# A change to a kernel

A Trainium2 kernel in Tile. Each change is traced through the code before it is run; then its result is given, and at the end why.

## The inputs

From the reference program:

~~~python
D_MODEL = 2048
BATCH = 1
SEQ = 512
DEPTH = 1
CTX_LEN = 256
GRID_W = 64
D_MIX = D_MODEL
D_GDN = D_MIX // 2
D_RWKV = D_MIX - D_GDN
GDN_HEAD = 128
GDN_HEADS = D_GDN // GDN_HEAD
RWKV_HEAD = 64
RWKV_HEADS = D_RWKV // RWKV_HEAD
CONV_K = 5
CHUNK = 64
LORA_W = 96
LORA_A = 96
EPS = 1e-6
GN_EPS = 64e-5
GDN_COLS = 4 * D_GDN + 4 * GDN_HEADS
RWKV_SHIFT_COLS = 3 * D_RWKV + 2 * LORA_W + 2 * LORA_A
RWKV_COLS = RWKV_SHIFT_COLS + D_RWKV
IN_COLS = GDN_COLS + RWKV_COLS
_first_inputs = first_inputs
_narrow_inputs = first_inputs
D_MIX_2 = D_MODEL
HEAD_DIM = 64
D_ATTN = D_MIX_2 // 2
D_CONV = D_MIX_2 - D_ATTN
N_Q_HEADS = D_ATTN // HEAD_DIM
N_KV_HEADS = 4
GQA_GROUP = N_Q_HEADS // N_KV_HEADS
D_KV = N_KV_HEADS * HEAD_DIM
WINDOW = 128
BLOCK = 128
CONV_WIDTH = 31
CONV_GROUPS = D_CONV // HEAD_DIM
N_BUCKETS = 32
MAX_DISTANCE = 128
LN_EPS = 1e-5
ALPHA = (2.0 * DEPTH) ** 0.25
BETA = (8.0 * DEPTH) ** -0.25
D_IN = sum(SPLIT_SIZES)
_first_inputs_2 = second_inputs
def setup_inputs(seed=0):
    out = dict(first_inputs(seed))
    for name, value in second_inputs(seed + 1).items():
        if name != "x":
            out[name + "_2"] = value
    return out
def setup_inputs(seed=0):
    import zlib
    import numpy as np
    out = dict(_drawn_inputs(seed))
    spreads = {}
    factors = {'sinks_2': 2.88, 'conv_b_2': 8.0}
    for name, (base, spread) in spreads.items():
        noise = np.random.default_rng([zlib.crc32(name.encode()), seed]).standard_normal(out[name].shape)
        drawn = base * np.exp(spread * noise) if base else spread * noise
        out[name] = jnp.asarray(drawn.astype(out[name].dtype))
    for name, factor in factors.items():
        out[name] = (out[name] * factor).astype(out[name].dtype)
    return out
~~~

## The kernel

This version passes the check below. Parts that the changes do not touch are left out, as marked.

~~~python
import functools
import math
from contextlib import ExitStack
import numpy as np
import concourse.bass as bass
import concourse.tile as tile
from concourse import mybir
FT = mybir.dt.float32
FR = mybir.dt.float32r
AF = mybir.ActivationFunctionType
OP = mybir.AluOpType
AX = mybir.AxisListType
PSUM = bass.MemoryType.PSUM
DRAM = bass.MemoryType.DRAM
P = 128
D = 2048
KT = 16
NX = 512
NCTX = 256
NTOK = NX + NCTX
EPS = 1e-6
NH = 8
KA = 13
def _pack(cols):
    off, pos, parts = {}, 0, []
    for name, a in cols:
        off[name] = pos
        pos += a.shape[1]
        parts.append(a)
    return np.ascontiguousarray(np.concatenate(parts, axis=1).astype(np.float32)), off
def _vec(a):
    return np.asarray(a).reshape(-1, P).T
def _pad(a, n):
    a = np.asarray(a)
    return np.concatenate([a, np.zeros((n - a.shape[0],) + a.shape[1:], a.dtype)], axis=0)
def _wtiles(w, k=D):
    kt = k // P
    n = w.shape[1] // P
    return np.ascontiguousarray(w.reshape(kt, P, n, P).transpose(2, 1, 0, 3))
VOFF = {}
def _rwkv_mask(d):
    s = np.arange(64)
    a = s[:, None] < s[None, :]
    r = (s[:, None] + s[None, :] <= 63) if d else (s[:, None] <= s[None, :])
    return np.tile(np.concatenate([a, r], axis=1), (2, 1)).astype(np.float32)
# ... lines 46 to 58 left out
class Acc:
    def __init__(self, tc):
        self.tc, self.first, self.after = tc, {}, None
    def __call__(self, out, lhsT, rhs, sync=False):
        half = out.start_partition() if callable(out.start_partition) else out.start_partition
        first = self.first.get(half)
        i = self.tc.nc.tensor.matmul(out, lhsT, rhs, start=first is None, stop=True, skip_group_check=True)
        if first is None:
            self.first[half] = i
        else:
            self.tc.add_manual_dep(i.ins, (self.after or first).ins.name, mybir.DependencyInfo(
                mybir.DependencyClass.Sync if sync else mybir.DependencyClass.NoSync, mybir.DependencyReason.DATA), reason="accumulates behind the first")
        return i
# ... lines 72 to 136 left out
    r0 = 4128
# ... lines 138 to 146 left out
        for c0 in (r0, r0 + 1024, r0 + 2048, r0 + 3456):
# ... lines 148 to 167 left out
def _mark(nc, label):
    pass
def build(tc, a, dbg=None):
    nc = tc.nc
    mark = lambda l: _mark(nc, l)
    tile_pool = functools.partial(tc.tile_pool, reuse_waits="tile")
    PE, V, S, G, SY = nc.tensor, nc.vector, nc.scalar, nc.gpsimd, nc.sync
    root = ExitStack()
    with root:
        cst = root.enter_context(tile_pool(name="cst", bufs=1))
        dram = root.enter_context(tile_pool(name="scr", bufs=1, space=DRAM))
        CO = VOFF["consts"]
        consts = cst.tile([P, a["consts"].shape[1]], FT, name="consts")
        vecs = {}
        def load_vecs(nm, pool, eng):
            vecs[nm] = pool.tile([P, a[nm].shape[1]], FT, name=nm)
            eng.dma_start(vecs[nm], a[nm])
        def cc(name, n=1):
            return consts[:, CO[name]:CO[name] + n]
        def vc(name, i=0, n=1):
            nm = next(v for v in vecs if name in VOFF[v])
            return vecs[nm][:, VOFF[nm][name] + i:VOFF[nm][name] + i + n]
        ident = cc("ident", P)
        ones = cc("ones").to_broadcast([P, P])
        y_scr = dram.tile([KT, P, NX], FT, name="y_scr")
        mh = cst.tile([P, 1], FT, name="mh")
        V.memset(mh, -0.5)
        def rsqrt_pow(out, in_, n):
            G.tensor_tensor(out, in_, mh[:in_.shape[0]].to_broadcast([in_.shape[0], n]), op=OP.pow)
        cacts = cst.tile([P, 2, KT], FT, name="cacts")
        ada = cst.tile([P, 3, KT], FT, name="ada")
        wpool = root.enter_context(tile_pool(name="w", bufs=3))
        cctx = ExitStack()
        hxp = cctx.enter_context(tile_pool(name="hx", bufs=1))
        actx = ExitStack()
        hctx = ExitStack()
        hcp = hctx.enter_context(tile_pool(name="hc", bufs=1, side="right"))
        hxh = [hxp.tile([P, NX], FR, name=f"hxh{k}") for k in range(KT)]
        hch = [hcp.tile([P, NCTX], FR, name=f"hch{k}") for k in range(KT)]
        hxl, hcl = [None] * KT, [None] * KT
        mm = [actx.enter_context(tile_pool(name="mps", bufs=2, space=PSUM))]
        def split_w(src):
            shape = list(src.shape)
            raw = wpool.tile(shape, FT, name="w_f", bufs=4)
            SY.dma_start(raw, src)
            wh = wpool.tile(shape, FR, name="w_h", bufs=2)
            wl = wpool.tile(shape, FR, name="w_l", bufs=2)
            S.activation(wh, raw, AF.Copy)
            G.tensor_tensor(wl, raw, wh, op=OP.subtract)
            return wh, wl
        lps = ExitStack()
        lp = lps.enter_context(tile_pool(name="lps", bufs=1, space=PSUM))
        with ExitStack() as ph:
            sb = ph.enter_context(tile_pool(name="n_sb", bufs=1))
# ... lines 222 to 224 left out
            th = sb.tile([P, 32], FT, name="c_th")
            cact = sb.tile([P, KT, 2], FT, name="cact")
# ... lines 227 to 234 left out
            crow = sb.tile([P, 2, D], FT, name="crow")
            junk = sb.tile([P, D], mybir.dt.bfloat16, name="n_junk")
            sjunk = sb.tile([P, D], mybir.dt.bfloat16, name="s_junk")
            for i in range(2):
                for g in range(4):
                    pc = mm[0].tile([P, 4, P], FT, name="pc", tag="mm")
# ... lines 241 to 243 left out
            xT = [hxp.tile([P, NX], FT, name=f"xT{k}", tag=f"hxl{k}") for k in range(KT)]
            cT = [hcp.tile([P, NCTX], FT, name=f"cT{k}", tag=f"hcl{k}") for k in range(KT)]
            def rows_t(t):
                xt = sb.tile([P, D], FT, name="xt", tag="big", bufs=7)
                SY.dma_start(xt, a["x"][(t - 2) * P:(t - 1) * P] if t >= 2 else a["ctx"][t * P:(t + 1) * P])
                ss = sb.tile([P, 1], FT, name="n_ss", bufs=2)
# ... lines 250 to 253 left out
                for g in range(4):
                    pt = mm[0].tile([P, 4, P], FT, name="px", tag="mm")
# ... lines 256 to 260 left out
            mod = sb.tile([P, 2, KT, 2], FT, name="mod")
            bg = sb.tile([P, KT], FT, name="bg")
            V.tensor_scalar(bg, vc("b_ada", KT, KT), 1.0, None, op0=OP.add)
            lx = [lp.tile([P, NX], FT, name=f"lx{i}") for i in range(4)]
            lc = [lp.tile([P, 2, NCTX], FT, name=f"lc{i}") for i in range(2)]
            lca = [Acc(tc), Acc(tc)]
            def dots(t, out):
                wt = sb.tile([P, D], FT, name="wt", tag="big", bufs=7)
                SY.dma_start(wt, a["w_ada_t"][t])
                for i in range(2):
                    V.scalar_tensor_tensor(junk, wt, 1.0, crow[:, i, :], op0=OP.mult, op1=OP.mult, accum_out=out[:, i:i + 1])
            def mod_dots(kt):
                dots(kt, mod[:, 1, kt])
                V.tensor_scalar(mod[:, 1, kt, :], mod[:, 1, kt, :], bg[:, kt:kt + 1], vc("norm_g", kt), op0=OP.add, op1=OP.mult)
                if kt % 4 == 3:
                    dots(KT + kt // 4, mod[:, 0, kt])
                    V.tensor_scalar(mod[:, 0, kt, :], mod[:, 0, kt, :], vc("b_ada", kt), None, op0=OP.add)
            def shift_cols(b):
                pa = mm[0].tile([2, NX], FT, name="pa", tag="mm")
                for q in range(4):
                    wk = sb.tile([P, 4, 384], FT, name="wk", tag="big", bufs=7, padded_shape=[P, 4, 512])
# ... lines 282 to 288 left out
                ar = sb.tile([2, NX], FT, name="ar")
                V.tensor_copy(ar[:, :384], pa[:, :384])
                pt = mm[0].tile([P, 3, 2], FT, name="pt", tag="mm")
# ... lines 292 to 294 left out
            for kt in range(KT):
# ... lines 296 to 300 left out
                for i, (src, hi, lo, pool, n) in enumerate(((xT, hxh, hxl, hxp, NX), (cT, hch, hcl, hcp, NCTX))):
                    hf = sb.tile([P, n], FT, name=f"hf{i}", bufs=2)
# ... lines 303 to 305 left out
                    lo[kt] = pool.tile([P, n], FR, name=f"h{nm}l{kt}", tag=f"h{nm}l{kt}")
# ... lines 307 to 311 left out
        lora_scr = dram.tile([2, 2, 96, NTOK], FT, name="lora_scr")
        def in_proj(wt, x=True, ctx=True, pace=ExitStack):
            px = mm[0].tile([P, NX], FT, name="mm") if x else None
            pc = mm[0].tile([P, NX], FT, name="mm") if ctx else None
# ... lines 316 to 325 left out
            return px, pc
        def shift_ranges(first, half_at):
            if not half_at:
                return [(0, P, first)]
            r = [(0, half_at, 0)]
            s0 = half_at
            while s0 < P:
                step = 32 if s0 % 64 else 64
                r.append((s0, s0 + step, 1))
                s0 += step
            return r
# ... lines 337 to 356 left out
        omu = cst.tile([P, 28], FT, name="omu")
# ... lines 358 to 360 left out
        gk = gsb.enter_context(tile_pool(name="gk", bufs=1))
        consts_a = gk.tile([P, a["consts_a"].shape[1]], FT, name="consts_a")
        S.dma_start(consts_a, a["consts_a"])
        load_vecs("vecs_a", gk, S)
        ga = gsb.enter_context(tile_pool(name="ga", bufs=1))
        gtmp = ExitStack()
        gp = gtmp.enter_context(tile_pool(name="g0", bufs=1))
        gates = gp.tile([P, 6, 32], FT, name="gates")
        for i in range(4):
            px, pc = lx[i], lc[i // 2][:, i % 2]
            m = vc("mu", 24 + i)
            dst = ga.tile([96, NTOK], FT, name="lo", tag="t3", bufs=4)
# ... lines 373 to 377 left out
            if i == 0:
                graw = ga.tile([P, NTOK], FT, name="graw", tag="t3", bufs=4)
# ... lines 380 to 382 left out
        gps = gsb.enter_context(tile_pool(name="gps", bufs=2, space=PSUM))
        pg = gps.tile([P, 6, 32], FT, name="pg", tag="g")
# ... lines 385 to 388 left out
        def gt(name, pool=None):
            return (pool or gp).tile([P, 6, 2, 8], FT, name=name)
# ... lines 391 to 394 left out
        V.tensor_tensor(su, su, sx, op=OP.min)
        S.activation(su, su, AF.Exp)
        V.tensor_scalar(sv, su, 2.0, None, op0=OP.add)
        V.reciprocal(sv, sv)
        V.tensor_tensor(su, su, sv, op=OP.mult)
        V.tensor_tensor(sv, su, su, op=OP.mult)
# ... lines 401 to 403 left out
        V.scalar_tensor_tensor(sw, sw, 1.0, su, op0=OP.add, op1=OP.mult)
        V.tensor_scalar(sw, sw, 2.0, None, op0=OP.mult)
        V.scalar_tensor_tensor(sx, sx, 0.0, sw, op0=OP.max, op1=OP.add)
        alog = gp.tile([P, 16], FT, name="alog")
# ... lines 408 to 413 left out
        V.tensor_scalar(beta, beta, 0.5, 0.5, op0=OP.mult, op1=OP.add)
        NR = 6
        rst = gp.tile([8, NTOK], FT, name="rst")
# ... lines 417 to 420 left out
        for d in range(2):
            rows = gp.tile([8, NR, NTOK], FT, name=f"rows{d}")
            for g0 in range(0, 6, 4):
                n = min(4, 6 - g0)
                pr = gps.tile([8, 4, P], FT, name="pr", tag="g")
# ... lines 426 to 432 left out
            tot = gp.tile([8, 12, 4], FT, name="tot")
# ... lines 434 to 443 left out
            E = r4[:, 3]
# ... lines 445 to 454 left out
            for r in range(NR):
                pr = gps.tile([P, 6, 8], FT, name="prt", tag="g")
# ... lines 457 to 464 left out
        gp = gsb.enter_context(tile_pool(name="g1", bufs=1))
        bstate = gsb.enter_context(tile_pool(name="g2", bufs=1))
        cps = gsb.enter_context(tile_pool(name="cps", bufs=2, space=PSUM))
        DG = bstate.tile([P, 32, 32], FT, name="DG")
        G.memset(DG, 0.0)
        PW = NTOK + 6
        def gdn_head(h):
            mark(f"g{h} inproj")
            ws = {}
            for i, nm in enumerate(("k", "v", "q", "z")):
                ws[nm] = in_proj(a["w_in"][4 * h + i], ctx=nm in "kv")
                px, pc = ws[nm]
                if nm == "z":
                    zt = ga.tile([P, NX], FT, name="zt", tag="z", bufs=2)
                    zth = ga.tile([P, NX], FT, name="zth", tag="t3", bufs=4)
# ... lines 480 to 482 left out
                raw = ga.tile([P, PW], FT, name="raw", tag="t3", bufs=4)
# ... lines 484 to 495 left out
                acc = ga.tile([P, PW], FT, name="acc", tag="t3", bufs=4)
# ... lines 497 to 499 left out
                th = ga.tile([P, PW], FT, name="th", tag="t3", bufs=4)
                S.activation(th[:, :n], acc[:, :n], AF.Tanh, scale=0.5)
                ws[nm] = (acc, th)
                if nm == "k":
                    KQ = ga.tile([P, 1280], FT, name="KQ", bufs=2)
# ... lines 505 to 508 left out
                elif nm == "v":
                    V2 = ga.tile([P, PW], FT, name="V2", tag="t3", bufs=4)
# ... lines 511 to 518 left out
            pss = gps.tile([P, 10], FT, name="pss", tag="g")
            for c0, src in ((0, kc2), (2, kqx[:, :, 0]), (6, kqx[:, :, 1])):
                n = src.shape[1]
                sq = gp.tile([P, 4, P], FT, name="sq")
# ... lines 523 to 526 left out
            ssv = gp.tile([P, 10], FT, name="ssv", bufs=2)
            rn = gp.tile([P, 10], FT, name="rn", bufs=2)
            V.tensor_scalar(ssv, pss, 4 * EPS, None, op0=OP.add)
            rsqrt_pow(rn, ssv, 10)
            nkh = gp.tile([P, 6], FT, name="nkh", bufs=2)
            V.scalar_tensor_tensor(nkh, ssv[:, :6], 0.5, rn[:, :6], op0=OP.mult, op1=OP.mult)
            rk2 = gp.tile([P, 6], FT, name="rk2", bufs=2)
            V.tensor_tensor(rk2, rn[:, :6], rn[:, :6], op=OP.mult)
            bb = gp.tile([P, 6, 2], FT, name="bb", bufs=2)
            V.tensor_tensor(bb, beta[:, :, :, h], rk2.rearrange("p (c o) -> p c o", o=1).to_broadcast([P, 6, 2]), op=OP.mult)
            nb = gp.tile([P, 6, 2], FT, name="nb", bufs=2)
            V.tensor_scalar(nb, bb, -1.0, None, op0=OP.mult)
            be = gp.tile([P, 6, 2], FT, name="be", bufs=2)
            V.tensor_tensor(be, bb, etl[:, :, :, h], op=OP.mult)
            Kt = gp.tile([P, 6, P], FT, name="Kt", bufs=2)
            nkV = gp.tile([P, 6, P], FT, name="nkV", bufs=2)
            for c0, n in ((0, 4), (4, 2)):
                pt = gps.tile([P, 4, P], FT, name="ptk", tag="g")
# ... lines 545 to 547 left out
                pt = gps.tile([P, 4, P], FT, name="ptv", tag="g")
# ... lines 549 to 554 left out
            AT = gp.tile([P, 12, P], FT, name="AT", bufs=2)
            at = [gp.tile([P, 4, P], FT, name=f"at{d}", bufs=2) for d in range(2)]
            Qe = [gp.tile([P, 4, P], FT, name=f"Qe{d}", bufs=2) for d in range(2)]
            for c in range(6):
                pg = gps.tile([P, 4, P], FT, name="pgm", tag="g")
# ... lines 560 to 565 left out
                for d in range(2):
                    dm = gp.tile([P, P], FT, name="dm", bufs=2)
# ... lines 568 to 575 left out
                    if c >= 2:
                        V.tensor_tensor(at[d][:, c - 2, :], pg[:, 1, :], dm, op=OP.mult)
                        eg = gp.tile([P, P], FT, name="eg", bufs=2)
# ... lines 579 to 585 left out
            oacc = gp.tile([P, 4, P], FT, name="oacc")
            st = [None, None]
            for i in range(6):
                for d in range(2):
                    c = i if d == 0 else (1 - i if i < 2 else 7 - i)
                    pch = cps.tile([P, 3, P], FT, name="pch")
                    if st[d] is None:
                        R = nkV[:, c, :]
                    else:
                        PE.matmul(pch[:, 0, :], Kc(c), st[d], start=True, stop=True)
                        R = gp.tile([P, P], FT, name="R", bufs=2)
                        V.scalar_tensor_tensor(R, pch[:, 0, :], neg[:, c, d, h:h + 1], nkV[:, c, :], op0=OP.mult, op1=OP.add)
                    PE.matmul(pch[:, 1, :], Xc(d, c), R, start=True, stop=True)
                    if i < 5:
                        We = gp.tile([P, P], FT, name="We", bufs=2)
                        S.activation(We, pch[:, 1, :], AF.Copy, scale=be[:, c, d:d + 1])
                        PE.matmul(pch[:, 2, :], Kt[:, c, :], We, start=True, stop=True)
                        ns = gp.tile([P, P], FT, name="ns", tag=f"ns{d}", bufs=2)
# ... lines 604 to 607 left out
                    if c >= 2:
                        Wb = gp.tile([P, P], FT, name="Wb", bufs=2)
                        V.tensor_scalar(Wb, pch[:, 1, :], bb[:, c, d:d + 1], None, op0=OP.mult)
                        po = gps.tile([P, P], FT, name="po", tag="o", bufs=1)
# ... lines 612 to 620 left out
            oss = gp.tile([P, 4], FT, name="oss")
            osq = gp.tile([P, P], mybir.dt.bfloat16, name="osq")
            for c in range(4):
                S.activation(osq, oacc[:, c, :], AF.Square, accum_out=oss[:, c:c + 1])
            qs = gp.tile([P, 4], FT, name="qs")
# ... lines 626 to 632 left out
            pt = gps.tile([P, 4, P], FT, name="pto", tag="o", bufs=1)
# ... lines 634 to 638 left out
        gdng = gk.tile([P, 1], FT, name="gdng")
        V.tensor_scalar(gdng, vc("gdn_g"), 0.5, None, op0=OP.mult)
        def lanes_solve(L, tmp):
            n = L.shape[0]
            U = L.rearrange("l t s -> l s t")
            for k in range(30, 0, -1):
                r, c, nc_ = slice(0, k), slice(k + 1, 32), 31 - k
                t = tmp[:, :k * nc_].rearrange("l (r c) -> l r c", c=nc_)
                V.tensor_tensor(t, U[:, r, k:k + 1].to_broadcast([n, k, nc_]), U[:, k:k + 1, c].to_broadcast([n, k, nc_]), op=OP.mult)
                V.tensor_tensor(U[:, r, c], U[:, r, c], t, op=OP.add)
            V.memset(L.rearrange("l t s -> l (t s)")[:, ::33], 1.0)
        def flip_back(dst, src):
            for c0, n in ((0, 4), (4, 2)):
                pt = gps.tile([P, 4, P], FT, name="ptf", tag="i", bufs=1)
                for c in range(n):
                    PE.transpose(pt[:, c, :], src[:, c0 + c, :], ident)
                S.activation(dst[:, c0:c0 + n, :], pt[:, :n, :], AF.Copy)
        def invert(AT):
            flip_back(AT[:, 6:], AT[:, 6:])
            blk = lambda b: slice(32 * b, 32 * b + 32)
            L = gp.tile([P, 32, 32], FT, name="L")
# ... lines 660 to 667 left out
            XT = L.rearrange("l t s -> l (t s)")[:, :768].rearrange("p (j t) -> p j t", j=12)
# ... lines 669 to 673 left out
            Y = DG[:, 12:24]
            for be in range(2):
                f, s = blk(2 * be), blk(2 * be + 1)
                py = gps.tile([P, 12, 32], FT, name="py", tag="i", bufs=1)
# ... lines 678 to 680 left out
                px_ = gps.tile([P, 12, 32], FT, name="pxo", tag="i", bufs=1)
# ... lines 682 to 689 left out
            for j0 in (0, 6):
                py = gps.tile([P, 6, 64], FT, name="py2", tag="i", bufs=1)
# ... lines 692 to 694 left out
                px_ = gps.tile([P, 6, 64], FT, name="pxo2", tag="i", bufs=1)
# ... lines 696 to 699 left out
        mix_scr = {nm: dram.tile([8, P, n], FT, name="mix_" + nm) for nm, n in (("r", NX), ("k", NTOK), ("v", NTOK), ("z", NX))}
        def rwkv_kinds(which, p):
            if which == "r":
                x = [(0, P, "left")] if p < 6 else [(0, 96, "left"), (96, P, "right")] if p == 6 else [(0, P, "right")]
                return x, [(0, P, "prev")]
            if which == "k":
                x = [(0, P, "right")] if p < 5 else [(0, 64, "right"), (64, P, "up")] if p == 5 else [(0, P, "up")]
                c = [(0, P, "prev")] if p < 5 else [(0, 64, "prev"), (64, P, "next")] if p == 5 else [(0, P, "next")]
                return x, c
            x = [(0, P, "up")] if p < 4 else [(0, 32, "up"), (32, 64, "down"), (64, P, "down")] if p == 4 else [(0, P, "down")]
            return x, [(0, P, "next")]
        def rwkv_proj(p, pool, ctx, pace=ExitStack, **slot):
            mark(f"rp{p}")
            for i, nm in enumerate("rkvz"):
                if ctx and nm in "rz":
                    continue
                px, pc = in_proj(a["w_in"][32 + 4 * p + i], x=not ctx, ctx=ctx, pace=pace)
                n, t = NCTX if ctx else NX, 8 * i + p
                m = pool.tile([P, n], FT, name="m" + nm, **slot)
                if nm == "z":
                    zth = pool.tile([P, NX], FT, name="mzth", **slot)
                    S.activation(zth, px, AF.Tanh, scale=0.5)
                    V.scalar_tensor_tensor(m, zth, 1.0, px, op0=OP.add, op1=OP.mult)
                else:
                    kx, kc = rwkv_kinds(nm, p)
                    shift_mix(m, m, px, pc[:, :NCTX] if ctx else None, vc("mu", t), omu[:, t:t + 1], kx, kc)
                o = 0 if ctx or nm in "rz" else NCTX
                SY.dma_start(mix_scr[nm][p, :, o:o + n], m)
        xT_scr = dram.tile([KT, P, NX], FT, name="xT_scr")
        def transpose_x(kt):
            xin = ga.tile([P, 4, P], FT, name="xin", tag="t3", bufs=4)
            SY.dma_start(xin, a["x"].rearrange("(t p) c -> p t c", p=P)[:, :, kt * P:(kt + 1) * P])
            pt = gps.tile([P, 4, P], FT, name="ptx", tag="g")
            for t in range(4):
                PE.transpose(pt[:, t, :], xin[:, t, :], ident)
            xo = ga.tile([P, NX], FT, name="xo", tag="t3", bufs=4)
            S.activation(xo, pt.rearrange("p t c -> p (t c)"), AF.Copy)
            SY.dma_start(xT_scr[kt], xo)
# ... lines 738 to 748 left out
        if dbg == "gdn":
            with tile_pool(name="dbg", bufs=1) as dp:
                for i in range(nheads):
                    o = dp.tile([P, NX], FT, name="o")
# ... lines 753 to 760 left out
        r0 = rsb.enter_context(tile_pool(name="r0", bufs=1, side="right"))
        gsb.close()
        actx.close()
        rp = rsb.enter_context(tile_pool(name="r1", bufs=1))
        mm[0] = rsb.enter_context(tile_pool(name="mps2", bufs=2, space=PSUM))
        gps = rsb.enter_context(tile_pool(name="rps", bufs=2, space=PSUM))
        cps = rsb.enter_context(tile_pool(name="rcps", bufs=2, space=PSUM))
        C0 = float(-0.5 * np.exp(-0.5))
        rst64 = r0.tile([P, NTOK // 3], mybir.dt.bfloat16, name="rst64")
# ... lines 770 to 772 left out
        ka1 = r0.tile([P, 8], FT, name="ka1")
# ... lines 774 to 776 left out
        consts_r = r0.tile([P, a["consts_r"].shape[1]], FT, name="consts_r")
# ... lines 778 to 781 left out
        NC = 12
# ... lines 783 to 785 left out
        def t3(name, n=NTOK):
            return r0.tile([P, n], FT, name=name, tag="t3", bufs=8)
        def t2(name):
            return rp.tile([P, NX], FT, name=name, tag="t2", bufs=2)
        def pg_(shape, name):
            return gps.tile(shape, FT, name=name, tag="g", bufs=2)
        def rwkv_pair(p):
            mark(f"r{p} k2")
            kk_ = t3("kmix")
            SY.dma_start(kk_, mix_scr["k"][p])
            vv = t3("vmix")
            SY.dma_start(vv, mix_scr["v"][p])
            rr = t2("rmix")
            SY.dma_start(rr, mix_scr["r"][p])
            k2, k2r = t3("k2"), t3("k2r")
            V.tensor_scalar(k2, kk_, vc("k_k", p), None, op0=OP.mult)
            sq = k2r
            S.activation(sq, kk_, AF.Square, scale=vc("k_k", p))
            pss = pg_([P, 6, 2], "rpss")
            for c in range(6):
                PE.matmul(pss[:, c, :], sq[:, c * P:(c + 1) * P], bcol, start=True, stop=True, skip_group_check=True)
            rk2 = rp.tile([P, 6, 2], FT, name="rrk2")
            V.tensor_scalar(rk2, pss, -2.0, -2.0 * EPS, op0=OP.mult, op1=OP.add)
            V.reciprocal(rk2, rk2)
            rk2b = t3("rk2b").rearrange("p (c h t) -> p c h t", c=6, h=2)
            V.tensor_copy(rk2b, rk2.rearrange("p c (h o) -> p c h o", o=1).to_broadcast([P, 6, 2, 64]))
            rk2b = rk2b.rearrange("p c h t -> p c (h t)")
            for c0, n in ((0, 2), (2, 4)):
                pb = pg_([P, 4, P], "rpb")
                for c in range(n):
                    PE.transpose(pb[:, c, :], rk2b[:, c0 + c, :], ident)
                sl = slice(c0 * P, (c0 + n) * P)
                V.tensor_tensor(k2r[:, sl], k2[:, sl], pb[:, :n, :].rearrange("p c t -> p (c t)"), op=OP.mult)
            ksum = t2("ksum")
            oa = rp.tile([P, NX], FT, name="oa").rearrange("p (m h t) -> p m h t", m=4, h=2)
            for d in range(2):
                rwkv_dir(p, d, kk_, k2, k2r, vv, rr, ksum, oa)
            mark(f"r{p} out")
            bv = rwkv_pair.bv
            zt = rp.tile([P, NX], FT, name="rzt")
            SY.dma_start(zt, mix_scr["z"][p])
            oa8 = oa.rearrange("p m h t -> p (m h) t")
            mean = rp.tile([P, 8], FT, name="gmean")
            var = rp.tile([P, 8], FT, name="gvar")
            osq = rp.tile([P, NX], FT, name="rosq").rearrange("p (m t) -> p m t", m=8)
            bc8 = lambda t: t.rearrange("p (j o) -> p j o", o=1).to_broadcast([P, 8, 64])
            V.tensor_reduce(mean, oa8, axis=AX.X, op=OP.add)
            V.tensor_scalar(mean, mean, 1.0 / 64, None, op0=OP.mult)
            V.tensor_tensor(oa8, oa8, bc8(mean), op=OP.subtract)
            S.activation(osq, oa8, AF.Square)
            V.tensor_reduce(var, osq, axis=AX.X, op=OP.add)
            V.tensor_scalar(var, var, 1.0 / 64, 64e-5, op0=OP.mult, op1=OP.add)
            rsqrt_pow(var, var, 8)
            V.tensor_tensor(oa8, oa8, bc8(var), op=OP.mult)
            pt = cps.tile([P, 4, P], FT, name="rpto", tag="pU")
            for m in range(4):
                PE.transpose(pt[:, m, :], oa[:, m].rearrange("p h t -> p (h t)"), ident)
            yt = rp.tile([P, NX], FT, name="ryt", tag="rosq")
            S.activation(yt, pt.rearrange("p m t -> p (m t)"), AF.Identity, scale=vc("gn", p), bias=vc("gn", 8 + p))
            G.tensor_tensor(yt, yt, bv, op=OP.add)
            G.tensor_tensor(yt, yt, zt, op=OP.mult)
            S.dma_start(y_scr[8 + p], yt)
        def rwkv_dir(p, d, kk_, k2, k2r, vv, rr, ksum, oa):
            mark(f"r{p}{d} prep")
            rv = (lambda t: t[:, :, ::-1]) if d else (lambda t: t)
            A = rp.tile([P, 20, 64], FT, name="A", bufs=2)
            Gt = rp.tile([P, 20, 2, 64], FT, name="Gt", bufs=2)
            bk = rp.tile([P, NC, P], FT, name="bk", bufs=2)
            UV = rp.tile([P, NC, 2, 64], FT, name="UV", bufs=2)
            WC = rp.tile([P, NC, 2], FT, name="WC", bufs=2)
            wup = rp.tile([96, 2, P], FT, name="wup", bufs=2)
# ... lines 857 to 892 left out
            BK = rp.tile([P, NC, 2, 64], FT, name="BK")
# ... lines 894 to 919 left out
            L = rp.tile([64, 32, 32], FT, name="rL")
            T = rp.tile([64, 32, 32], FT, name="rT")
# ... lines 922 to 928 left out
            YT = L.rearrange("l t s -> l (t s)")[:, :768].rearrange("p (j t) -> p j t", j=24)
# ... lines 930 to 942 left out
            v00 = rp.tile([P, P], FT, name="v00", tag="wup", bufs=2)
# ... lines 944 to 951 left out
            GS = rp.tile([P, NC, 2, 64], FT, name="GS", bufs=2)
# ... lines 953 to 963 left out
            if d:
# ... lines 965 to 967 left out
                bv = rwkv_pair.bv = rp.tile([P, NX], FT, name="bv")
                V.scalar_tensor_tensor(bv, vv[:, NCTX:], 0.5, pb, op0=OP.mult, op1=OP.mult)
            mark(f"r{p}{d} lvl")
            for j0 in (0, 12):
                py = gps.tile([P, 12, 32], FT, name="rpy", tag="l")
# ... lines 973 to 975 left out
                py = gps.tile([P, 12, 32], FT, name="rpx", tag="l")
# ... lines 977 to 980 left out
            for c0 in range(0, NC, 4):
                pt = gps.tile([P, 4, 2, 64], FT, name="rmx", tag="l")
# ... lines 983 to 988 left out
            for i in range(NC):
                c = step_chunk[d][i]
                pU = cps.tile([P, 2, 64], FT, name="pU", tag="pU")
# ... lines 992 to 996 left out
                if i < NC - 1:
# ... lines 998 to 1000 left out
                    for h, hp_ in enumerate(halves):
                        step = acc(pU[64:, h], bk[:, c, hp_], UV[:, i, h, :])
                    steps.append(step.ins)
                    V.tensor_tensor(GS[64:, i + 1], pU[64:], WC[64:, i].rearrange("p (h o) -> p h o", o=1).to_broadcast([64, 2, 64]), op=OP.mult)
            mark(f"r{p}{d} o")
            po = cps.tile([P, 4, 2, 64], FT, name="rpo", tag="pU")
# ... lines 1007 to 1018 left out
        steps = []
        class Pace:
            def __init__(self, per_step):
                self.per_step, self.first, self.n = per_step, max(0, len(steps) - 46), 0
            def __call__(self):
                i = self.first + self.n // self.per_step
                self.n += 1
                return tc.issue_after(steps[min(i, len(steps) - 1)])
        for p in range(1, min(2, npairs)):
            rwkv_proj(p, r0, False, tag="mix", bufs=2)
        for p in range(npairs):
            with tc.high_priority(offset=4000):
                rwkv_pair(p)
            if p + 2 < npairs:
                rwkv_proj(p + 2, r0, False, Pace(4), tag="mix", bufs=2)
        mark("fill ada")
        spare = ["hxh13", "hxh14", "hxl14", "hxh15", "hxl15"]
        def ada_cols(acc, wts, wsrc, cvec):
            for k in range(KT):
                wt = wts(k)
                SY.dma_start(wt, wsrc[k])
                sc = cvec[:, k:k + 1]
                if k == 0:
                    V.tensor_scalar(acc, wt, sc, None, op0=OP.mult)
                else:
                    V.scalar_tensor_tensor(acc, wt, sc, acc, op0=OP.mult, op1=OP.add)
        for b in range(12):
            acc = hxp.tile([P, 512], FT, name="aacc", tag=spare[0])
            ada_cols(acc, lambda k: hxp.tile([P, 512], FT, name="awt", tag=spare[1 + k % 4]),
                     a["w_ada_g"][b] if b < 4 else a["w_ada_2"][b - 4], cacts[:, min(b // 4, 1)])
            pm = gps.tile([P, 4], FT, name="pm", tag="g", bufs=2)
            for j in range(4):
                PE.matmul(pm[:, j:j + 1], acc[:, j * P:(j + 1) * P], cc("ones"), start=True, stop=True, skip_group_check=True)
            V.tensor_copy(ada[:, b // 4, 4 * (b % 4):4 * (b % 4) + 4], pm)
        mark("fill out")
        def load_y(yf, k, pool):
            S.dma_start(yf, y_scr[k])
            hxh[k] = pool.tile([P, NX], FR, name=f"hxh{k}")
            hxl[k] = pool.tile([P, NX], FR, name=f"hxl{k}")
            S.activation(hxh[k], yf, AF.Copy)
            G.tensor_tensor(hxl[k], yf, hxh[k], op=OP.subtract)
        def out_cols(po, w, k0, k1, pace=ExitStack):
            for q in range(k0, k1, 4):
                n = min(4, k1 - q)
                wh, wl = split_w(w[:, q - k0:q - k0 + n, :])
                for k in range(n):
                    for i, (w_, h_) in enumerate(((wh, hxh), (wl, hxh), (wh, hxl))):
                        with pace():
                            PE.matmul(po, w_[:, k, :], h_[q + k], start=(q + k == k0 and i == 0), stop=(q + k == k1 - 1 and i == 2))
        part_scr = dram.tile([KT, P, NX], FT, name="part_scr")
        pace = Pace(6)
        pace.first -= 46 * 1
        for k in range(KA):
            load_y(r0.tile([P, NX], FT, name="yf", tag="mix", bufs=2), k, hxp)
        for n in range(KT):
            po = mm[0].tile([P, NX], FT, name="mm")
            out_cols(po, a["w_out_a"][n], 0, KA, pace)
            pe = r0.tile([P, NX], FT, name="pe", tag="mix", bufs=2)
            S.activation(pe, po, AF.Copy)
# ... lines 1078 to 1080 left out
        if dbg == "rwkv":
            with tile_pool(name="dbg", bufs=1) as dp:
                for i in range(npairs):
                    o = dp.tile([P, NX], FT, name="o")
# ... lines 1085 to 1089 left out
        lp = late.enter_context(tile_pool(name="late", bufs=1))
        load_vecs("vecs2", lp, S)
        hxp = late.enter_context(tile_pool(name="hx2", bufs=1))
        x1_scr = dram.tile([KT, P, NX], FT, name="x1_scr")
        cph = ExitStack()
        cp = cph.enter_context(tile_pool(name="c1", bufs=1))
        ops = cph.enter_context(tile_pool(name="ops", bufs=2, space=PSUM))
        gate = lp.tile([P, KT], FT, name="gate1")
        mod2 = lp.tile([P, 2, KT], FT, name="mod2")
        V.tensor_tensor(gate, ada[:, 0], vc("b_ada_g", 0, KT), op=OP.add)
        V.tensor_tensor(mod2.rearrange("p a k -> p (a k)"), ada[:, 1:].rearrange("p a k -> p (a k)"), vc("b_ada_2", 0, 2 * KT), op=OP.add)
        fs = lp.tile([P, KT], FT, name="fs")
        V.scalar_tensor_tensor(fs, mod2[:, 1], 1.0, vc("fng", 0, KT), op0=OP.add, op1=OP.mult)
        for k in range(KA, KT):
            load_y(cp.tile([P, NX], FT, name="yf", bufs=3), k, cp)
        X1 = [cp.tile([P, NX], FT, name=f"X1_{n}") for n in range(KT)]
        pss = ops.tile([P, 4], FT, name="pss", bufs=1)
        acc = Acc(tc)
        sq = {}
        for n in range(KT):
            part = cp.tile([P, NX], FT, name="part", bufs=3)
            SY.dma_start(part, part_scr[n])
            xt = cp.tile([P, NX], FT, name="xt", bufs=3)
            SY.dma_start(xt, xT_scr[n])
            po = ops.tile([P, NX], FT, name="po", tag="o", bufs=4)
# ... lines 1115 to 1117 left out
            sq[n] = cp.tile([P, NX], FT, name="sq", bufs=4)
# ... lines 1119 to 1123 left out
        rs = cp.tile([P, 4], FT, name="rs")
        V.tensor_scalar(rs, pss, 1.0 / D, EPS, op0=OP.mult, op1=OP.add)
        rsqrt_pow(rs, rs, 4)
        prs = ops.tile([P, 4, P], FT, name="prs", bufs=1)
        for t in range(4):
            PE.transpose(prs[:, t, :], rs[:, t:t + 1].to_broadcast([P, P]), ident)
        rsb = cp.tile([P, NX], FT, name="rsb")
        S.activation(rsb, prs.rearrange("p t c -> p (t c)"), AF.Copy)
        for kt in range(KT):
            V.tensor_tensor(X1[kt], X1[kt], rsb, op=OP.mult)
            hf = cp.tile([P, NX], FT, name="h2f", bufs=2)
            V.tensor_scalar(hf, X1[kt], fs[:, kt:kt + 1], mod2[:, 0, kt:kt + 1], op0=OP.mult, op1=OP.add)
            hxh[kt] = hxp.tile([P, NX], FR, name=f"hxh{kt}")
            hxl[kt] = hxp.tile([P, NX], FR, name=f"hxl{kt}")
# ... lines 1138 to 1143 left out
        if dbg == "x1":
            with tile_pool(name="dbg", bufs=1) as dp:
                for i in range(KT):
                    o = dp.tile([P, NX], FT, name="o", bufs=2)
# ... lines 1148 to 1151 left out
        dp = dph.enter_context(tile_pool(name="d1", bufs=1))
        atx = ExitStack()
        at_ = atx.enter_context(tile_pool(name="d2", bufs=1))
        dpx = ExitStack()
        mm[0] = dpx.enter_context(tile_pool(name="mps3", bufs=3, space=PSUM))
        dps = dpx.enter_context(tile_pool(name="dps", bufs=2, space=PSUM))
        w2 = a["w_in_2"]
        mark("D bias")
        rel = at_.tile([33, 16], FT, name="rel")
        S.dma_start(rel, a["rel_bias"])
        oneh = at_.tile([33, 384], FT, name="oneh")
        S.dma_start(oneh, a["onehot"])
        bscr = dram.tile([16, P * 384], FT, name="bscr")
        bias = at_.tile([P, 16, 256], FT, name="bias")
        pb = dps.tile([16, 384], FT, name="pbias", tag="g")
        PE.matmul(pb, rel, oneh, start=True, stop=True)
        brow = at_.tile([16, 384], FT, name="brow")
# ... lines 1169 to 1173 left out
        def f2(name):
            return dp.tile([P, NX], FT, name=name, tag="f2", bufs=6)
        def silu2(px, name, pool_tile):
            th = f2(name + "th")
            S.activation(th, px, AF.Tanh, scale=0.5)
            V.scalar_tensor_tensor(pool_tile, th, 1.0, px, op0=OP.add, op1=OP.mult)
            return pool_tile
        mark("D glu")
        CW = 30
        uc = [dp.tile([P, NX], FT, name=f"uc{t}") for t in range(8)]
        for t in range(8):
            pa, pb = [mm[0].tile([P, NX], FT, name="mm") for _ in range(2)]
# ... lines 1186 to 1194 left out
            up = at_.tile([P, NX + CW], FT, name="up", bufs=2)
# ... lines 1196 to 1203 left out
        kd = [at_.tile([P, NX], FT, name=f"kd{i}") for i in range(4)]
        vt = [at_.tile([P, 4, P], FT, name=f"vt{i}") for i in range(2)]
        for i in range(2):
# ... lines 1207 to 1209 left out
            pt = dps.tile([P, 4, P], FT, name="ptv2", tag="g")
# ... lines 1211 to 1223 left out
        def ln_sum():
            acc = dp.tile([P, NX], FT, name="vsum")
            G.tensor_tensor(acc, uc[0], uc[1], op=OP.add)
            for t in range(2, 8):
                G.tensor_tensor(acc, acc, uc[t], op=OP.add)
            st["acc"] = acc
        def ln_mean():
            pm = dps.tile([P, NX], FT, name="csump", tag="g")
            PE.matmul(pm, ones, st["acc"], start=True, stop=True)
            st["row"] = dp.tile([P, NX], FT, name="crow")
            S.activation(st["row"], pm, AF.Copy, scale=1.0 / 1024)
            st["vsum"] = dp.tile([P, NX], FT, name="vsum")
            ln_centre(0, 4)
        def ln_centre(t0, t1):
            for t in range(t0, t1):
                G.tensor_tensor(uc[t], uc[t], st["row"], op=OP.subtract)
                if t == 0:
                    S.activation(st["vsum"], uc[t], AF.Square)
                else:
                    sq = f2("csq")
                    S.activation(sq, uc[t], AF.Square)
                    G.tensor_tensor(st["vsum"], st["vsum"], sq, op=OP.add)
        def ln_var():
            pm = dps.tile([P, NX], FT, name="pvar", tag="g")
            for t in range(4):
                PE.matmul(pm[:, t:t + 1], st["vsum"][:, t * P:(t + 1) * P], cc("ones"), start=True, stop=True, skip_group_check=True)
            cv = dp.tile([P, 4], FT, name="cv")
            V.tensor_scalar(cv, pm[:, :4], 1.0 / 1024, 1e-5, op0=OP.mult, op1=OP.add)
            rsqrt_pow(cv, cv, 4)
            pm = dps.tile([P, 4, P], FT, name="pvar2", tag="g")
            for t in range(4):
                PE.transpose(pm[:, t, :], cv[:, t:t + 1].to_broadcast([P, P]), ident)
            S.activation(st["row"], pm.rearrange("p t c -> p (t c)"), AF.Copy)
        def ln_out(t0, t1):
            for t in range(t0, t1):
                G.tensor_tensor(uc[t], uc[t], st["row"], op=OP.mult)
                V.tensor_scalar(uc[t], uc[t], vc("cln_g", t), vc("cln_b", t), op0=OP.mult, op1=OP.add)
                th = f2("clth")
                S.activation(th, uc[t], AF.Tanh, scale=0.5)
                V.scalar_tensor_tensor(uc[t], th, 1.0, uc[t], op0=OP.add, op1=OP.mult)
                V.tensor_scalar(uc[t], uc[t], 0.5, None, op0=OP.mult)
                ph_[t] = dp.tile([P, NX], FR, name=f"pwh{t}")
                pl_[t] = dp.tile([P, NX], FR, name=f"pwl{t}")
                S.activation(ph_[t], uc[t], AF.Copy)
                G.tensor_tensor(pl_[t], uc[t], ph_[t], op=OP.subtract)
        ln_steps = [ln_sum, ln_mean, lambda: ln_centre(4, 8), ln_var, lambda: ln_out(0, 3), lambda: ln_out(3, 6), lambda: ln_out(6, 8)]
        SB = (0, 128, 384, 640, 896)
        for t in range(8):
            px, _ = in_proj(w2[20 + t], ctx=False)
            qt = at_.tile([P, NX], FT, name="qt", bufs=2)
            S.activation(qt, px, AF.Copy, scale=0.125)
            px, _ = in_proj(w2[28 + t], ctx=False)
            sg = silu2(px, "sg", dp.tile([P, NX], FT, name="sg", bufs=2))
            po = dps.tile([P, NX], FT, name="po", tag="o", bufs=1)
            kv = t // 2
            for j in range(2):
                h = 2 * t + j
                half = slice(64 * j, 64 * j + 64)
                s = at_.tile([P, 896], FT, name="s", bufs=2)
                for g in range(2):
                    pss = dps.tile([P, 512], FT, name="pss", tag="s")
# ... lines 1285 to 1295 left out
                m = at_.tile([P, 4], FT, name="m", bufs=2)
# ... lines 1297 to 1300 left out
                den = at_.tile([P, 2, 4], FT, name="den", bufs=2)
# ... lines 1302 to 1310 left out
                pT = at_.tile([P, 7, P], FT, name="pT", bufs=2)
                for c0, n in ((0, 4), (4, 3)):
                    pt = dps.tile([P, 4, P], FT, name="ptp", tag="g")
# ... lines 1314 to 1331 left out
        yp = dph.enter_context(tile_pool(name="d3", bufs=1))
        yh, yl = [None] * KT, [None] * KT
        def split_y(y, k, hi, lo):
            yh[k], yl[k] = hi, lo
            S.activation(hi, y, AF.Copy)
            G.tensor_tensor(lo, y, hi, op=OP.subtract)
        for t in range(8):
            px, _ = in_proj(w2[36 + t], ctx=False)
            sg = silu2(px, "sgc", dp.tile([P, NX], FT, name="sg", bufs=2))
            pp = mm[0].tile([P, NX], FT, name="mm")
# ... lines 1342 to 1350 left out
            split_y(yc, 8 + t, dp.tile([P, NX], FR, name=f"yh{8 + t}", tag=f"uc{t}"), yp.tile([P, NX], FR, name=f"yl{8 + t}"))
            for k in range(2 * t, min(2 * t + 2, 8)):
                ya = f2("yl")
                SY.dma_start(ya, y_scr[k])
                split_y(ya, k, yp.tile([P, NX], FR, name=f"yh{k}"), yp.tile([P, NX], FR, name=f"yl{k}"))
        mark("E")
        dpx.close()
        eps_ = dph.enter_context(tile_pool(name="eps", bufs=2, space=PSUM))
        big = lambda name, tag: hxp.tile([P, 512], FT, name=name, tag=tag)
        small = lambda name, tag: dp.tile([P, 512], FT, name=name, tag=tag)
# ... lines 1361 to 1364 left out
        bst = dp.tile([P, 4, 4, 6], FT, name="bst")
        def gate_row(b):
            acc = small("aacc", "pwl0")
            ada_cols(acc, lambda k: small("awt", f"pwl{1 + k % 3}"), a["w_ada_2"][8 + b], cacts[:, 1])
            bias = small("gbias", "pwl4")
            S.dma_start(bias, a["b_rows"][0:1, 512 * b:512 * b + 512].to_broadcast([P, 512]))
            pr = eps_.tile([P, 512], FT, name="pgate", tag="g")
            PE.matmul(pr, ones, acc, start=True, stop=True)
            out = small("gate", f"pwl{5 + b % 2}")
            V.tensor_tensor(out, pr, bias, op=OP.add)
            return out
        def evac(b, t, po, gate):
            xr = eps_.tile([P, 4, P], FT, name="xr", tag="g")
# ... lines 1378 to 1382 left out
            if b == 3:
                mv = dp.tile([P, 3], FT, name="mv", bufs=2)
# ... lines 1385 to 1393 left out
        for b, ts in ((0, range(4)), (1, range(4)), (2, range(4)), (3, (0, 1)), (3, (2, 3))):
            po = {t: eps_.tile([P, 512], FT, name="po", tag="o", bufs=6) for t in ts}
# ... lines 1396 to 1411 left out
def kernel(**inputs):
# ... lines 1413 to 1416 left out
    for name, arr in host_layout(inputs).items():
        arr = np.ascontiguousarray(arr)
        arrays["in_" + name] = arr
        aps[name] = nc.dram_tensor("in_" + name, arr.shape, mybir.dt.from_np(arr.dtype), kind="ExternalInput").ap()
    aps["out"] = nc.dram_tensor("out_0", (NX, D), FT, kind="ExternalOutput").ap()
# ... lines 1422 to 1426 left out
~~~

## The check

Each version is built for the chip and then run in the instruction-level simulator with its race detector on. The run must end, and the outputs must be finite and agree with the reference within bounds. A version can fail by a data race, a semaphore race, a deadlock, NaN or inf, wrong values, a read of memory that it has not written, or a refusal by the build. The simulator fills memory that was never written with NaN and refuses most reads of bytes that still belong to an earlier tile. Tile gives a tile its slot at its first write; tiles of one tag take their slots in the order in which the code first writes them, while other ready work may be reordered; a deadlock over slots is found when the kernel is built. The race detector takes semaphore waits and drains, with what follows from them, as order. Queue order serves between TensorE's matmuls and transposes, except in the row-tile case below; on another engine it does not order a compute instruction's write after an earlier compute instruction's read, whatever the distance. It also counts as data races, when nothing orders them, two engines on one PSUM bank and 32-partition quadrant, reads included; two matmuls from different row tiles of one tiling mode into one bank and quadrant; and two Pool instructions in which different Q7 cores both read or both write the same 16 partitions, the cores being counted from each operand's start partition. A wait on an engine's compute instruction covers its earlier compute instructions. Most reads of SBUF or PSUM bytes last written under another tensor's name are refused, padding included.

## Change 1, to the kernel above

~~~diff
--- before.py
+++ after.py
@@ -822,7 +822,7 @@
                 rwkv_dir(p, d, kk_, k2, k2r, vv, rr, ksum, oa)
             mark(f"r{p} out")
             bv = rwkv_pair.bv
-            zt = rp.tile([P, NX], FT, name="rzt")
+            zt = rp.tile([P, NX], FT, name="rzt", tag="rosq")
             SY.dma_start(zt, mix_scr["z"][p])
             oa8 = oa.rearrange("p m h t -> p (m h) t")
             mean = rp.tile([P, 8], FT, name="gmean")
@@ -840,7 +840,7 @@
             pt = cps.tile([P, 4, P], FT, name="rpto", tag="pU")
             for m in range(4):
                 PE.transpose(pt[:, m, :], oa[:, m].rearrange("p h t -> p (h t)"), ident)
-            yt = rp.tile([P, NX], FT, name="ryt", tag="rosq")
+            yt = oa.rearrange("p m h t -> p (m h t)")
             S.activation(yt, pt.rearrange("p m t -> p (m t)"), AF.Identity, scale=vc("gn", p), bias=vc("gn", 8 + p))
             G.tensor_tensor(yt, yt, bv, op=OP.add)
             G.tensor_tensor(yt, yt, zt, op=OP.mult)
@@ -1024,32 +1024,47 @@
                 i = self.first + self.n // self.per_step
                 self.n += 1
                 return tc.issue_after(steps[min(i, len(steps) - 1)])
+        def gate_sums(wts, wsrc, cvec, hooks=None):
+            acc = None
+            for k in range(KT):
+                wt = wts(k)
+                SY.dma_start(wt, wsrc(k))
+                with hooks() if hooks else ExitStack():
+                    if acc is None:
+                        V.tensor_scalar(wt, wt, cvec[:, k:k + 1], None, op0=OP.mult)
+                    else:
+                        V.scalar_tensor_tensor(wt, wt, cvec[:, k:k + 1], acc, op0=OP.mult, op1=OP.add)
+                acc = wt
+            return acc
+        def ada_cols(n, pace=None):
+            for b in range(len(done), len(done) + n):
+                mark("fill ada")
+                done.append(b)
+                w, sl = (a["w_ada_g"][b // 2] if b < 8 else a["w_ada_2"][(b - 8) // 2]), slice(256 * (b % 2), 256 * (b % 2) + 256)
+                acc = gate_sums(lambda k: rp.tile([P, 256], FT, name="awt", bufs=3), lambda k: w[k, :, sl], cacts[:, min(b // 8, 1)], pace)
+                pm = gps.tile([P, 2], FT, name="pm", tag="l")
+                for j in range(2):
+                    PE.matmul(pm[:, j:j + 1], acc[:, j * P:(j + 1) * P], cc("ones"), start=True, stop=True, skip_group_check=True)
+                V.tensor_copy(ada[:, b // 8, 2 * (b % 8):2 * (b % 8) + 2], pm)
+        done = []
+        AD = (2,3,3,3,3,3,3,3,1)
+        class Beside:
+            def __init__(self):
+                self.first, self.n = max(0, len(steps) - 46), 0
+            def __call__(self):
+                i = self.first + self.n // 2 * 2 - (self.n >= 24)
+                self.n += 1
+                return tc.issue_after(steps[min(i, len(steps) - 1)])
         for p in range(1, min(2, npairs)):
             rwkv_proj(p, r0, False, tag="mix", bufs=2)
+        ada_cols(AD[0])
         for p in range(npairs):
             with tc.high_priority(offset=4000):
                 rwkv_pair(p)
+            if AD[p + 1]:
+                ada_cols(AD[p + 1], Beside())
             if p + 2 < npairs:
-                rwkv_proj(p + 2, r0, False, Pace(4), tag="mix", bufs=2)
-        mark("fill ada")
-        spare = ["hxh13", "hxh14", "hxl14", "hxh15", "hxl15"]
-        def ada_cols(acc, wts, wsrc, cvec):
-            for k in range(KT):
-                wt = wts(k)
-                SY.dma_start(wt, wsrc[k])
-                sc = cvec[:, k:k + 1]
-                if k == 0:
-                    V.tensor_scalar(acc, wt, sc, None, op0=OP.mult)
-                else:
-                    V.scalar_tensor_tensor(acc, wt, sc, acc, op0=OP.mult, op1=OP.add)
-        for b in range(12):
-            acc = hxp.tile([P, 512], FT, name="aacc", tag=spare[0])
-            ada_cols(acc, lambda k: hxp.tile([P, 512], FT, name="awt", tag=spare[1 + k % 4]),
-                     a["w_ada_g"][b] if b < 4 else a["w_ada_2"][b - 4], cacts[:, min(b // 4, 1)])
-            pm = gps.tile([P, 4], FT, name="pm", tag="g", bufs=2)
-            for j in range(4):
-                PE.matmul(pm[:, j:j + 1], acc[:, j * P:(j + 1) * P], cc("ones"), start=True, stop=True, skip_group_check=True)
-            V.tensor_copy(ada[:, b // 4, 4 * (b % 4):4 * (b % 4) + 4], pm)
+                rwkv_proj(p + 2, r0, False, Pace(3), tag="mix", bufs=2)
         mark("fill out")
         def load_y(yf, k, pool):
             S.dma_start(yf, y_scr[k])
@@ -1364,8 +1379,7 @@
         lnb = [small(f"lnb{b}", f"pwh{4 + b}") for b in range(4)]
         bst = dp.tile([P, 4, 4, 6], FT, name="bst")
         def gate_row(b):
-            acc = small("aacc", "pwl0")
-            ada_cols(acc, lambda k: small("awt", f"pwl{1 + k % 3}"), a["w_ada_2"][8 + b], cacts[:, 1])
+            acc = gate_sums(lambda k: small("awt", f"pwl{k % 4}"), lambda k: a["w_ada_2"][8 + b, k], cacts[:, 1])
             bias = small("gbias", "pwl4")
             S.dma_start(bias, a["b_rows"][0:1, 512 * b:512 * b + 512].to_broadcast([P, 512]))
             pr = eps_.tile([P, 512], FT, name="pgate", tag="g")
~~~

### Trace

1. The diff, in order.
 - `zt` in `rwkv_pair` gets `tag="rosq"` in pool `rp`; it had its own slot, `rzt`.
 - `yt` stops being a tile of tag `rosq` and becomes a flat view of `oa`.
 - `gate_sums` is new. It scales each weight tile in place and carries the sum in the newest tile.
 - `ada_cols(n, pace)` replaces the old one: blocks of 256 columns, tile `awt` in `rp` with `bufs=3`, PSUM tile `pm` `[P, 2]` in `gps` tag `l`.
 - `done`, `AD` and `Beside` are new. The calls sit before and inside the pair loop, and `Pace(4)` becomes `Pace(3)`.
 - The old "fill ada" loop over spare `hxp` tags is removed.
 - `gate_row` uses `gate_sums` over tags `pwl0` to `pwl3`.

2. Which tiles now have tag `rosq`? The pool is `rp = rsb.enter_context(tile_pool(name="r1", bufs=1))`. One is `zt = rp.tile([P, NX], FT, name="rzt", tag="rosq")`. The other is `osq = rp.tile([P, NX], FT, name="rosq")`, with no tag given. Is its tag its name? The kernel itself relies on that. The tiles named `f"hxh{k}"` in a list comprehension are reused by `tag=spare[0]`, that is `"hxh13"`, and `v00` takes `tag="wup"` beside a tile named `wup`. So `osq` is in tag `rosq` too. Neither call passes `bufs`, so the tag has one slot of 512 * 4 = 2048 bytes per partition.

3. Order of first writes in pair 0. `rwkv_pair` is printed in full. After both calls of `rwkv_dir`:
 - `SY.dma_start(zt, mix_scr["z"][p])` first writes `zt`.
 - `mean` is reduced and scaled and `oa8` is centred; none of these touch the tag.
 - `S.activation(osq, oa8, AF.Square)` first writes `osq`.
 Tiles of one tag are first written in code order, so `zt` takes the single slot and `osq` is next in line. A scheduler that put `osq` first would avoid the wait, but the stated order excludes that.

4. When does `zt` give the slot back? Its only reader is `G.tensor_tensor(yt, yt, zt, op=OP.mult)`, near the end. Release depends on all accessors, so the slot is held until that instruction has run. What does it need?
 - `yt` from `S.activation(yt, pt..., AF.Identity, ...)`, then the Pool add of `bv`.
 - `pt` from four `PE.transpose(pt[:, m, :], oa[:, m]...)`.
 - `oa` after `V.tensor_tensor(oa8, oa8, bc8(var), op=OP.mult)`.
 - `var` after `rsqrt_pow(var, var, 8)` and `V.tensor_reduce(var, osq, ...)`.
 - `osq` from the Square activation.
 So the release of `zt` waits for a read of `osq`, and the write of `osq` waits for the release of `zt`. Both tiles are live together, and there is one slot.

5. Does anything open that circle? In the old code `zt` had its own slot. `osq` was dead after the second reduce, and `yt` came after it in the tag, so `osq` was released before `yt` needed the slot. Now `yt` has left the tag and `zt` has entered it ahead of `osq`. No second reader order, extra buffer or conditional exists in the printed body, and the high-priority context changes priority only. The circle already holds at `p = 0`, with no earlier pair involved. The build reports such a slot deadlock.

6. Is the view `yt` of `oa` itself sound? `oa` is `[p, m, h, t]` with sizes 4, 2, 64, contiguous, so `p (m h t)` is 512 columns. The transposes read `oa` before the activation overwrites it; these are accesses to one tile, which Tile orders. The store to `y_scr[8 + p]` reads `oa` before the next pair takes the slot. This closes.

7. `gate_sums` with three `awt` slots. At k=0 slot 0 is scaled. At k=1 slot 1 becomes wt1*c + slot 0, and slot 0 is then free. At k=3 the DMA needs slot 0, whose last read was at k=1. At k=15 the sum is in slot 0, read by two matmuls; the next block begins in slot 1. Each Vector instruction needs two of the tiles at most, so likely no circle arises. The in-place Vector operands are the same range element by element, and the scalar `cvec[:, k:k + 1]` is `[P, 1]`.

8. Do the block counts cover `ada`? `AD` sums to 2 + 7*3 + 1 = 24. Block 0 writes `ada[:, 0, 0:2]`; block 8 reads `w_ada_2[0]` and writes `ada[:, 1, 0:2]`; block 23 reads `w_ada_2[7]`, columns 256 to 511, and writes `ada[:, 2, 14:16]`. With eight pairs `AD[p + 1]` ends at index 8. `cacts` index `min(b // 8, 1)` matches the old `min(b // 4, 1)`. `done` is bound before the first call. All 48 columns are written.

9. `pm` shares tag `l` of `gps` with `rpy`, `rpx` and `rmx`. It is padded to a bank already counted for that tag. Its writer is TensorE and its reader one Vector copy, so it frees without waiting on another tile of the tag.

10. `Beside` is called 48 times for three blocks. With `len(steps)` = 46 after pair 0, `first` = 0; n=0 gives 0, n=23 gives 22, and n=24 gives 23. No negative index arises. The target is an instruction traced earlier, so these edges alone make no circle.

11. `gate_row`: tags `pwl0` to `pwl3` rotate by `k % 4`, the sum ends in `pwl3` at k=15, and `pwl4`, `pwl5` and `pwl6` hold the bias and the gates. Two tiles needed at once in four slots is sound. Space in `rp` changes by 3 KiB for `awt` less 2 KiB for `rzt`; the full total cannot be formed from the printed lines.

12. Weighing. The new accumulation and the `oa` view hold up. The one fault is the single `rosq` slot: `zt` holds it until a multiply that depends on `osq`, which needs the same slot. It is certain at the first pair and met at build time, before any value or race can appear. The forecast is a deadlock over slots.

Verdict before the run: it deadlocks (chance of passing: 3 in 100).

### Result

The version deadlocked.

~~~text
DeadlockException: Deadlock detected!
Tile rosq_12674 (needed by I-12678, InstActivation from kernel.py::835) is waiting for a slot of tag 'rosq' (without tag= or offset=, a tile's tag is its name) of pool 'r1' (bufs=1); all of that tag's slots are held by rzt_12670.
Tile A_14615 (needed by I-14649, InstTensorCopy from kernel.py::891) is waiting for a slot of tag 'A' (without tag= or offset=, a tile's tag is its name) of pool 'r1' (bufs=2); all of that tag's slots are held by A_13191, A_13638.
Tile bv_13880 (needed by I-13881, InstTensorScalarPtr from kernel.py::969) is waiting for a slot of tag 'bv' (without tag= or offset=, a tile's tag is its name) of pool 'r1' (bufs=1); all of that tag's slots are held by bv_12456.
Tile w_h_14311 (needed by I-14313, InstActivation from kernel.py::215) is waiting for a slot of tag 'w_h' (without tag= or offset=, a tile's tag is its name) of pool 'w' (bufs=2); all of that tag's slots are held by w_h_14275, w_h_14293.
Tile w_f_14386 (needed by I-14387, InstDMACopy from kernel.py::212) is waiting for a slot of tag 'w_f' (without tag= or offset=, a tile's tag is its name) of pool 'w' (bufs=4); all of that tag's slots are held by w_f_14309, w_f_14327, w_f_14350, w_f_14368.
Tile WC_14619 (needed by I-14646, InstActivation from kernel.py::884) is waiting for a slot of tag 'WC' (without tag= or offset=, a tile's tag is its name) of pool 'r1' (bufs=2); all of that tag's slots are held by WC_13195, WC_13642.
Tile awt_15647 (needed by I-15648, InstDMACopy from kernel.py::1031) is waiting for a slot of tag 'awt' (without tag= or offset=, a tile's tag is its name) of pool 'r1' (bufs=3); all of that tag's slots are held by awt_15585, awt_15637, awt_15644.
If the tiles on a line above must be live at the same time, raise bufs= for their tag or give some of them another tag.
  line 1436, in kernel: with tile.TileContext(nc, schedule_with_timeline_sim=True) as tc:
~~~

## Trying a fix

Steps 3 and 4 found this fault: `rzt_12670` holds the one slot of tag `rosq` in pool `r1`, and `rosq_12674`, needed by the Square of line 835, waits for it. A repair can let `osq` go first; moving the `zt` load below its last read does so without more space.

~~~diff
--- before.py
+++ after.py
@@ -823,6 +823,4 @@
             mark(f"r{p} out")
             bv = rwkv_pair.bv
-            zt = rp.tile([P, NX], FT, name="rzt", tag="rosq")
-            SY.dma_start(zt, mix_scr["z"][p])
             oa8 = oa.rearrange("p m h t -> p (m h) t")
             mean = rp.tile([P, 8], FT, name="gmean")
@@ -835,4 +833,6 @@
             S.activation(osq, oa8, AF.Square)
             V.tensor_reduce(var, osq, axis=AX.X, op=OP.add)
+            zt = rp.tile([P, NX], FT, name="rzt", tag="rosq")
+            SY.dma_start(zt, mix_scr["z"][p])
             V.tensor_scalar(var, var, 1.0 / 64, 64e-5, op0=OP.mult, op1=OP.add)
             rsqrt_pow(var, var, 8)
~~~

`osq` now takes the slot first and frees it after the `var` reduction, which needs nothing of `zt`. The load then follows, and the next pair's `osq` waits only for the last multiply. Slot sizes are unchanged, so no space is added beyond the change's own net 1 KiB. The remaining risk is a fault that the deadlock hid, in the total of `rp` or in the `awt` and `pm` order; the traced lines show no circle there. Chance of passing: 85 in 100.

The patched version passed the check.

The run confirms that `zt` and `osq` can share one slot in this order, and that the rest of the change holds in the check, its space included; the patched version was not run on a chip. The patch cures the fault. It is not the only way to open the circle: a second slot for tag `rosq`, or a tag of its own for `zt`, would also open it, with `zt` still written first, if 2 KiB more per partition fits. The patch gives up only the overlap of the `z` load with the work before the `var` reduction, since the load now waits for the last read of `osq`. No part of the change is lost.

## Why change 1 failed

The rule is the check's: tiles of one tag are first written in the order of the code, and a held slot is free only after its tile's last use. In a single-slot tag the tile written first must therefore not depend, for its last use, on the one queued behind it. Before the change `zt` had a tag of its own, and `ryt` followed an `osq` that was already dead.

On a chip. The build stops while the instructions are being ordered, so no program exists and nothing reaches a chip.

The trace in hindsight. The forecast was right, for the right cause. Steps 3 to 5 decided it and hold. Step 10 speaks of edges made through `Beside`, but `tc.issue_after` ties only instructions on its target's engine: `steps` likely holds TensorE matmuls, made by an `acc` whose line is left out, and `gate_sums` wraps Vector instructions, so no such edge likely arises; its finding of no circle stands. The result settles step 2's question whether `osq`'s tag is its name. Recounted: 2 + 21 + 1 = 24 blocks, 48 calls of `Beside` for three blocks, 23 steps in each of two directions giving 46 after pair 0, the sum in slot 0 at k=15. The first build stopped before any value or race of steps 6 to 11 could show; the patched version ran them and passed. It also fits the space that step 11 left open. The `awt` entry in the message does not refute step 7's finding of no circle: with the same `gate_sums` and three slots the patched version builds.

To carry over. When a tile is moved onto another's single-slot tag, check that the last reader of the one written first does not depend on the tile queued behind it.
